# A change to a kernel

A Trainium2 kernel in Tile for eight cores. Each change is traced through the code before it is run; then its result is given, and at the end why.

## The inputs

From the reference program:

~~~python
D_MODEL = 2048
BATCH = 1
SEQ = 256
DEPTH = 2
GRID_W = 64
CTX_LEN = 256
HEAD_DIM = 128
AXIS_DIM = HEAD_DIM // 2
N_Q_HEADS = 8
N_KV_HEADS = 2
ATTN_W = N_Q_HEADS * HEAD_DIM
KV_W = N_KV_HEADS * HEAD_DIM
CONV_W = D_MODEL - ATTN_W
SHORT_K = 3
KV_LO = ATTN_W
KV_HI = ATTN_W + 2 * KV_W
EVEN_IN_W = KV_HI + 3 * CONV_W
HYENA_W = D_MODEL
FILTER_BANDS = 16
FILTER_EMB = 1 + 2 * FILTER_BANDS
FILTER_HIDDEN = 64
FILTER_MOD_SHIFT = 0.05
D_FF = 4 * D_MODEL
ROPE_THETA = 10000.0
Q_BLOCK = 128
EPS = 1e-6
N_EVEN = (DEPTH + 1) // 2
N_ODD = DEPTH // 2
LAST_CTX_READ = ((DEPTH - 1) // 2) * 2
kernel_name = 'hybrid_gqa_shortconv_hyena_dit'
~~~

The reference program's inputs, by name, type and shape, before any split over the cores:

~~~text
x: bfloat16 [1, 256, 2048]
c: bfloat16 [1, 2048]
ctx: bfloat16 [1, 256, 2048]
c_ctx: bfloat16 [2048]
mod_w: bfloat16 [2, 2048, 12288]
mod_b: bfloat16 [2, 12288]
norm_mix_g: bfloat16 [2, 2048]
norm_ffn_g: bfloat16 [2, 2048]
ffn_w1: bfloat16 [2, 2048, 8192]
ffn_w2: bfloat16 [2, 8192, 2048]
ev_w_in: bfloat16 [1, 2048, 4608]
ev_q_norm: bfloat16 [1, 128]
ev_k_norm: bfloat16 [1, 128]
ev_conv_w: bfloat16 [1, 3, 1024]
ev_w_out: bfloat16 [1, 2048, 2048]
od_w_in: bfloat16 [1, 2048, 6144]
od_conv_w: bfloat16 [1, 3, 6144]
od_conv_b: bfloat16 [1, 6144]
od_f_w1: bfloat16 [1, 33, 64]
od_f_b1: bfloat16 [1, 64]
od_f_freq: bfloat16 [1, 64]
od_f_w2: bfloat16 [1, 64, 64]
od_f_b2: bfloat16 [1, 64]
od_f_w3: bfloat16 [1, 64, 4096]
od_f_decay: bfloat16 [1, 4096]
od_skip: bfloat16 [1, 2048]
od_w_out: bfloat16 [1, 2048, 2048]
final_g: bfloat16 [2048]
~~~

## The kernel

This version passes the check below. Parts that the changes do not touch are left out, as marked.

~~~python
import math
from contextlib import ExitStack
import numpy as np
import ml_dtypes
import concourse.bass as bass
from concourse import mybir
ALL = ("core_a", "core_b", "hbm")
BF = mybir.dt.bfloat16
F32 = mybir.dt.float32
ACT = mybir.ActivationFunctionType
OP = mybir.AluOpType
AX = mybir.AxisListType
GROUPS = [list(range(8))]
EPS = 1e-6
D = 2048
# ... lines 16 to 27 left out
def _constants():
# ... lines 29 to 37 left out
    COS = np.zeros((128, n), np.float32)
    SIN = np.zeros((128, n), np.float32)
    for p in range(128):
        a, b, i = p // 64, (p // 32) % 2, p % 32
        COS[p] = cos[:, a * 32 + i]
        SIN[p] = sin[:, a * 32 + i] * (-1.0 if b == 0 else 1.0)
# ... lines 44 to 46 left out
    ident = np.eye(128, dtype=np.float32)
# ... lines 48 to 73 left out
def _body(tc, nc, ins, outs):
# ... lines 75 to 78 left out
    pid = nc.sync.partition_id()
    sy, V, A_, G_, T_ = nc.sync, nc.vector, nc.scalar, nc.gpsimd, nc.tensor
    es = ExitStack()
    with es:
        P = es.enter_context(tc.sbuf_pool(name="persist", bufs=1))
        MW = es.enter_context(tc.sbuf_pool(name="modw", bufs=7))
        PS = es.enter_context(tc.psum_pool(name="psum", bufs=1))
        TMP = es.enter_context(tc.sbuf_pool(name="tmp", bufs=2))
        def bank(i):
            return PS.tile([128, 512], F32, name=f"bk{i}", tag=f"bk{i}")
        def bankb(i):
            return PS.tile([128, 1024], BF, name=f"bkb{i}", tag=f"bk{i}")
        def rsqrt_mean(out, ss, n):
            c = out.shape[1]
            x = TMP.tile([128, c], F32, name=f"rx{c}", tag=f"rx{c}")
            xh = TMP.tile([128, c], F32, name=f"rh{c}", tag=f"rh{c}")
            t = TMP.tile([128, c], F32, name=f"rt{c}", tag=f"rt{c}")
            yi = TMP.tile([128, c], mybir.dt.int32, name=f"ry{c}", tag=f"ry{c}")
            V.tensor_scalar(x[:], ss, 1.0 / n, EPS, OP.mult, OP.add)
            V.tensor_scalar(yi[:], x[:].bitcast(mybir.dt.int32), -0.5, 0x5F3759DF, OP.mult, OP.add)
            V.tensor_scalar(xh[:], x[:], -0.5, None, OP.mult)
            y = yi[:].bitcast(F32)
            for it in range(2):
                if c == 1:
                    V.tensor_scalar(t[:], y, y, xh[:], OP.mult, OP.mult)
                else:
                    V.tensor_tensor(t[:], y, y, OP.mult)
                    V.tensor_tensor(t[:], t[:], xh[:], OP.mult)
                V.scalar_tensor_tensor(out if it == 1 else y, t[:], 1.5, y, OP.add, OP.mult)
        def gather(dst, src, stream):
            with tc.collective(replica_groups=GROUPS, shared_outs=[dst], sems=1, stream=stream) as cc:
                inc = cc.remote_dma_broadcast_einops(dst, src, remote_sem=cc.sems[0], repeat="R p f -> S p R f")
                cc.wait_inc(cc.sems[0], inc, acquire=[dst])
        def alltoall(dst, src, stream):
            with tc.collective(replica_groups=GROUPS, shared_outs=[dst], sems=1, stream=stream) as cc:
                inc = cc.remote_dma_broadcast_einops(dst, src, remote_sem=cc.sems[0], rearrange="R p S f -> S p R f")
                cc.wait_inc(cc.sems[0], inc, acquire=[dst])
        STR = ("A", "B")
# ... lines 117 to 137 stand in the diff
            for i in range(4):
                tl = MW.tile([128, 4, 256], BF, name="modw", tag="modw")
                sy.dma_start(out=tl[:], in_=modv[l][:, i * 4 : (i + 1) * 4, bass.ds(pid * 256 + ch * D, 256)])
                tls.append(tl)
            return tls
        startup = ExitStack()
        ST = startup.enter_context(tc.sbuf_pool(name="startup", bufs=1))
        x_sb = ST.tile([128, 2, D], BF, name="x_sb")
        c_sb = ST.tile([128, 2, D], BF, name="c_sb")
        hall = ST.tile([128, 16, 512], BF, name="hall")
        def load_rows(t_, n_):
            v_ = ins[n_][0].rearrange("(t p) d -> p t d", p=128)
            for tt in range(2):
                for q in range(2):
                    sy.dma_start(out=t_[:, tt, q * 1024 : (q + 1) * 1024], in_=v_[:, tt, q * 1024 : (q + 1) * 1024])
        load_rows(x_sb, "x")
        mw_sh = load_mod(0, 0)
        mw_sc = load_mod(0, 1)
        load_rows(c_sb, "ctx")
        win = P.tile([128, 16, 6, 128], BF, name="win", tag="win")
        winv = ins["ev_w_in"][0].rearrange("(k p) f -> p k f", p=128)
        kvh = pid // 4
        offs = [pid * 128, pid * 128 + 1536, pid * 128 + 2560, pid * 128 + 3584, kvh * 128 + 1024, kvh * 128 + 1280]
        def load_win(j):
            for i in range(4):
                sy.dma_start(
                    out=win[:, i * 4 : (i + 1) * 4, j, :],
# ... lines 165 to 178 stand in the diff
        COS, SIN = ropec[:, 0:256], ropec[:, 256:512]
        PERM = ropec[:, 512:640]
        IDS = f32c[:, 0:128]
        FT = f32c[0:33, 128:384]
        NTN = f32c[:, 384:386]
        ones_bf = P.tile([128, 128], BF, name="ones_bf")
        V.memset(ones_bf[:], 1.0)
        ones_f = P.tile([128, 128], F32, name="ones_f")
        V.memset(ones_f[:], 1.0)
        pcol = bankb(0)
        T_.transpose(pcol[:, 0:32], crow[:], ident[0:32, 0:32])
# ... lines 190 to 192 left out
        A_.activation(sg[:], ccol[:], ACT.Exp, scale=-1.0)
        V.tensor_scalar(sg[:], sg[:], 1.0, None, OP.add)
        V.reciprocal(sg[:], sg[:])
        sc_bf = P.tile([128, 16, 2], BF, name="sc_bf")
        V.tensor_tensor(
            sc_bf[:].rearrange("p k w -> p w k"),
            ccol[:].rearrange("p (w k) -> p w k", w=2),
# ... lines 200 to 219 stand in the diff
                    T_.matmul(
                        out_ap_fn(m),
                        tls[k // 4][:, k % 4, m * 128 : (m + 1) * 128],
                        sc_bf[:, k, 0:nw],
                        start=(k == 0 and m == 0 and not inner),
                        stop=(k == 15 and m == 1 and not inner),
# ... lines 226 to 244 stand in the diff
        V.scalar_tensor_tensor(tmp0[:], v0[:, 1, :, :], 1.0, bc2(MODB(0, 1)), OP.add, OP.add)
        V.tensor_tensor(mine0[:, 1, :, :], v0[:, 0, :, :], bc2(MODB(0, 0)), OP.add)
        V.tensor_tensor(mine0[:, 0, :, :], tmp0[:], bc2(GMIX(0)), OP.mult)
# ... lines 248 to 292 stand in the diff
                    T_.matmul(
                        pv[:, tt * 128 : (tt + 1) * 128],
                        hall[:, kt, tt * 128 : (tt + 1) * 128],
                        win[:, kt, 5, :],
                        start=(kt == 0 and tt == 0),
                        stop=(kt == 15 and tt == 3),
                    )
# ... lines 300 to 306 stand in the diff
        qf = ST.tile([128, 256], F32, name="qf")
        qg = ST.tile([128, 256], F32, name="qg")
# ... lines 309 to 321 stand in the diff
            IDS.unsqueeze(1).to_broadcast([128, 4, 128]),
# ... lines 323 to 360 stand in the diff
            V.tensor_scalar(mx[:], mx[:], rqs[:, h : h + 1], -1.0, OP.mult, OP.mult)
            pe_ = ST.tile([128, 512], BF, name="pe_", tag="pe_", bufs=2)
            sm = TMP.tile([128, 1], F32, name="sm", tag="sm")
            A_.activation(pe_[:], pS[h][:], ACT.Exp, bias=mx[:], scale=rqs[:, h : h + 1], accum_out=sm[:])
            pes.append(pe_)
            sms.append(sm)
        gatt = []
        for h in range(2):
            V.reciprocal(sms[h][:], sms[h][:])
            V.tensor_scalar(pes[h][:], pes[h][:], sms[h][:], None, OP.mult)
            for st in range(4):
                T_.transpose(pT[h][:, st * 128 : (st + 1) * 128], pes[h][:, st * 128 : (st + 1) * 128], ident)
            PT = ST.tile([128, 4, 128], BF, name="PT", tag="PT", bufs=2)
            if h == 0:
                V.tensor_copy(PT[:], pT[h][:, 0:512].rearrange("p (a b) -> p a b", a=4))
# ... lines 376 to 382 stand in the diff
            ap_ = ST.tile([128, 128], BF, name="attp", tag="attp", bufs=2)
            (A_.copy if h == 0 else V.tensor_copy)(ap_[:], po[h][:, 0:128])
# ... lines 385 to 391 stand in the diff
        G_.memset(gu[:], 0.0)
        csb = ST.tile([128, 256], F32, name="csb")
# ... lines 394 to 402 stand in the diff
        gather(gconv[:], cvp[:], STR[0])
        startup.close()
        FW = es.enter_context(tc.sbuf_pool(name="ffnw", bufs=1))
        def mods_mm(pm, tiles, col, inner=False):
            matvec(lambda m: pm[:, col + m : col + m + 1], tiles, 1, inner)
        def mods_out(pm, l, chunks, col):
            n = len(chunks)
            sb = P.tile([128, n, 2], F32, name=f"mods{l}_{chunks[0]}")
            c0 = l * 6 + chunks[0]
# ... lines 412 to 418 stand in the diff
        def scale_col(sc, g, name):
            a = P.tile([128, 2], F32, name=name)
            V.scalar_tensor_tensor(a[:], sc, 1.0, g, OP.add, OP.mult)
            return a
        def load_kt(dst, src, n, step):
            for i in range(0, n, step):
                sy.dma_start(out=dst[:, i : i + step], in_=src[:, i : i + step])
        def load_w1(l, ks):
            v1 = ins["ffn_w1"][l].rearrange("(k p) f -> p k f", p=128)
            ts = []
            for k in ks:
                t = FW.tile([128, 1024], BF, name="w1", tag="w1", bufs=16)
                for q in range(2):
                    sy.dma_start(out=t[:, q * 512 : (q + 1) * 512], in_=v1[:, k, q * 512 : (q + 1) * 512])
                ts.append(t)
            return ts
        def load_w2(l, ks):
            v2 = ins["ffn_w2"][l].rearrange("(k p) f -> p k f", p=128)
            ts = []
            for k in ks:
                t = FW.tile([128, D], BF, name="w2", tag="w2", bufs=8)
                for q in range(4):
                    sy.dma_start(out=t[:, q * 512 : (q + 1) * 512], in_=v2[:, k, q * 512 : (q + 1) * 512])
                ts.append(t)
            return ts
        def split_stat(dst, src):
            V.tensor_copy(dst[:, 0:1], src)
            V.tensor_tensor(dst[:, 1:2], src, dst[:, 0:1], OP.subtract)
        def send_normed(xin, h, A, SH, tag, b):
            sl = slice(h * 128, (h + 1) * 128)
            pay = P.tile([128, 260], BF, name=f"pay{tag}{h}", tag="pay", bufs=3)
            V.tensor_copy(pay[:, 0:258].rearrange("p (m c) -> p m c", m=2)[:, :, 128], SH)
            s2 = TMP.tile([128, 2, 128], BF, name="s2", tag="s2")
            V.tensor_tensor(s2[:], xin[:, :, sl], xin[:, :, sl], OP.mult)
            for m in range(2):
                A_.activation(pay[:, m * 129 : m * 129 + 128], xin[:, m, sl], ACT.Copy, scale=A[:, m : m + 1])
            pst = bank(b)
            for m in range(2):
                T_.matmul(pst[:, 0:1], s2[:, m, :], ones_bf[:, 0:1], start=(m == 0), stop=(m == 1))
            split_stat(pay[:, 258:260], pst[:, 0:1])
            g = P.tile([128, 8, 260], BF, name=f"g{tag}{h}", tag=f"g{h}", bufs=3)
            gather(g[:], pay[:], STR[h])
            return g
# ... lines 462 to 468 left out
        def row_scale_b(dg, tag, h, b):
            prb = bank(b)
# ... lines 471 to 474 left out
        def proj_kt(pts, w, g, kt, n, nk=16):
            R, m = kt // 2, kt % 2
# ... lines 477 to 485 left out
        def ffn1_evict(pts, rb, h):
            h1 = P.tile([128, 8, 128], BF, name=f"h1_{h}", tag=f"h1_{h}")
            for j, n in enumerate((3, 3, 2)):
                src = pts[j][:, 0 : n * 129].rearrange("p (a c) -> p a c", a=n)
# ... lines 490 to 508 left out
        def ffn2_evict(pts, h, l):
            pr = P.tile([128, 8, 256], BF, name=f"pr{h}", tag=f"pr{h}")
            for j in range(4):
                dst = pr[:, j * 2 : j * 2 + 2, :]
                src = pts[j][:].rearrange("p (s f) -> p s f", s=2)
# ... lines 514 to 517 left out
        def reduce_add(rr, xin, xout, G, h, b):
            sl = slice(h * 128, (h + 1) * 128)
            pt = bank(b)
# ... lines 521 to 547 left out
        sy.dma_start(out=fw[0:33, 0:64], in_=ins["od_f_w1"][0])
        sy.dma_start(out=fw[:, 64:128], in_=ins["od_f_w2"][0])
# ... lines 550 to 561 left out
        sy.dma_start(out=skb[:], in_=ins["od_skip"][0:1, :].to_broadcast([128, 256]))
# ... lines 563 to 569 left out
        gx = []
        pw = [bank(0), bank(1)]
        for h in range(2):
            sl = slice(h * 128, (h + 1) * 128)
            for part in range(2):
                for m in range(2):
                    ms = slice(m * 128, (m + 1) * 128)
                    for R in range(8):
                        T_.matmul(
                            pw[h][:, ms],
                            wout[:, R if part == 0 else 8 + R, ms],
                            gatt[h][:, R, :] if part == 0 else gconv[:, R, sl],
                            start=(part == 0 and m == 0 and R == 0),
                            stop=(part == 1 and m == 1 and R == 7),
                        )
        for h in range(2):
            sl = slice(h * 128, (h + 1) * 128)
            for m in range(2):
                V.scalar_tensor_tensor(
                    x1[:, m, sl], pw[h][:, m * 128 : (m + 1) * 128], G1_0[:, m : m + 1], xres[:, m, sl], OP.mult, OP.add
                )
            gx.append(send_normed(x1, h, A2_0, SH2_0, "f0", 2 if h == 0 else 4))
        fw1f = P.tile([33, 64], F32, name="fw1f")
        fw2f = P.tile([64, 64], F32, name="fw2f")
        fw3f = TMP.tile([64, 512], F32, name="fw3f", tag="u1", bufs=1)
        fq = P.tile([64, 1], F32, name="fq")
        adec = TMP.tile([128, 512], F32, name="adec", tag="u0", bufs=1)
        wd = TMP.tile([128, 2, 512], BF, name="wd", tag="u2", bufs=1)
        filt = P.tile([128, 2, 2, 256], BF, name="filt")
        MAGIC = 1.5 * 2.0**23
        def sine_layer(ps, bcol, name):
            y = P.tile([64, 256], F32, name=name + "y", tag="hfy")
            kk = P.tile([64, 256], F32, name=name + "k", tag="hfk")
            o = P.tile([64, 256], F32, name=name + "o", tag=name)
            V.tensor_scalar(y[:], ps, bcol, fq[:], OP.add, OP.mult)
            V.tensor_scalar(kk[:], y[:], MAGIC, None, OP.add)
            V.tensor_scalar(kk[:], kk[:], MAGIC, None, OP.subtract)
            V.tensor_tensor(y[:], y[:], kk[:], OP.subtract)
            A_.activation(o[:], y[:], ACT.Sin, scale=2 * math.pi * (1 - 1e-7))
            return o
# ... lines 610 to 616 stand in the diff
        hf = []
# ... lines 618 to 628 stand in the diff
            V.scalar_tensor_tensor(
                filt[:, tt, :, :].rearrange("p s f -> p (s f)"), wd[:, tt, :], 0.05, pfl[:], OP.add, OP.mult
            )
        w1 = load_w1(0, range(0, 6))
        mt10 = load_mod(1, 0)
        w1 += load_w1(0, range(6, 11))
        mt11 = load_mod(1, 1)
        w1 += load_w1(0, range(11, 16))
        pA = [bank(i) for i in (0, 1, 2)]
        pB = [bank(i) for i in (3, 4, 5)]
        wf = lambda kt, M: w1[kt][:, M * 128 : (M + 1) * 128]
        dgs = [row_scale_a(gx[0], 0), row_scale_a(gx[1], 1)]
# ... lines 641 to 655 left out
        lagged(
            lambda k: proj_kt(pA, wf, gx[0], k, 8),
            lambda k: proj_kt(pB, wf, gx[1], k, 8),
# ... lines 659 to 668 left out
        sy.dma_start(out=bfc[:, 128:1664], in_=bf_d[:, 128:1664])
        sy.dma_start(out=bfc[:, 1664:], in_=bf_d[:, 1664:])
# ... lines 671 to 678 left out
        odout = P.tile([128, 16, 256], BF, name="odout", tag="wout")
# ... lines 680 to 692 left out
        for b, dst, fa, ba, skip in ((0, Kr, C, C1, True), (1, Ks, S, S1n, False)):
            pK = bank(b)
            for kt in range(2):
                o = pK[:, kt * 256 : (kt + 1) * 256]
                for tt in range(2):
                    T_.matmul(o, fa[:, tt, kt * 128 : (kt + 1) * 128], filt[:, tt, 0, :], start=(tt == 0), stop=False)
                for tt in range(2):
                    T_.matmul(o, ba[:, tt, kt * 128 : (kt + 1) * 128], filt[:, tt, 1, :], start=False, stop=(tt == 1))
            o2 = pK[:].rearrange("p (a b) -> p a b", a=2)
            if skip:
                V.tensor_tensor(dst[:], o2, skb[:].unsqueeze(1).to_broadcast([128, 2, 256]), OP.add)
            else:
                A_.copy(dst[:], o2)
        x2 = P.tile([128, 2, 256], F32, name="x2", tag="xx", bufs=2)
        gh = []
        for h in range(2):
            reduce_add(rrs[h], x1, x2, G2_0, h, (2, 3)[h])
            gh.append(send_normed(x2, h, A1_1, SH1_1, "h", (4, 5)[h]))
        pmC = bank(6)
        pbuf = P.tile([128, 6, 258], F32, name="pbuf")
        G_.memset(pbuf[:, :, 0:1], 0.0)
        G_.memset(pbuf[:, :, 257:258], 0.0)
        od = P.tile([128, 6, 256], F32, name="od", tag="S2")
        dgh = [row_scale_a(gh[0], 0), row_scale_a(gh[1], 1)]
        pA = [bank(0), bank(1)]
        pB = [bank(2), bank(3)]
        order = (2, 3, 4, 5, 0, 1)
        wo = lambda kt, M: odin[:, kt, order[M] // 2, (order[M] % 2) * 128 : (order[M] % 2 + 1) * 128]
        for h, pts in ((0, pA), (1, pB)):
# ... lines 722 to 725 left out
            for j in range(2):
                src = pts[j][:, 0:387].rearrange("p (a c) -> p a c", a=3)
                t1 = TMP.tile([128, 3, 128], F32, name="t1", tag="t1")
                shc = TMP.tile([128, 3], F32, name="shc", tag="shc")
                V.tensor_copy(shc[:], src[:, :, 128])
                V.tensor_tensor(t1[:], src[:, :, 0:128], rbh[:].unsqueeze(1).to_broadcast([128, 3, 128]), OP.mult)
                for q in range(3):
# ... lines 733 to 750 stand in the diff
        for tt in range(2):
            for m in range(2):
                T_.transpose(
                    puT[:, tt * 256 + m * 128 : tt * 256 + (m + 1) * 128], ub[:, m, tt * 128 : (tt + 1) * 128], ident
                )
        uT = P.tile([128, 2, 256], BF, name="uT", tag="hf1")
        V.tensor_copy(uT[:], puT[:, 0:512].rearrange("p (a b) -> p a b", a=2))
        pUr, pUs = bank(5), bank(7)
        for dst, mat in ((pUr, C), (pUs, S)):
            for kt in range(2):
                for tt in range(2):
                    T_.matmul(
                        dst[:, kt * 256 : (kt + 1) * 256],
                        mat[:, tt, kt * 128 : (kt + 1) * 128],
                        uT[:, tt, :],
                        start=(tt == 0),
                        stop=(tt == 1),
                    )
        Ur = TMP.tile([128, 2, 256], BF, name="Ur", tag="u0", bufs=1)
        Us = TMP.tile([128, 2, 256], BF, name="Us", tag="u1", bufs=1)
        V.tensor_copy(Ur[:], pUr[:].rearrange("p (a b) -> p a b", a=2))
        A_.copy(Us[:], pUs[:].rearrange("p (a b) -> p a b", a=2))
        ya = TMP.tile([128, 2, 256], BF, name="ya", tag="u2", bufs=1)
        yb = TMP.tile([128, 2, 256], BF, name="yb", tag="u3", bufs=1)
        Yc = P.tile([128, 2, 256], BF, name="Yc", tag="hfy")
        Ysn = P.tile([128, 2, 256], BF, name="Ysn", tag="hfk")
        ya2 = TMP.tile([128, 2, 256], BF, name="ya2", tag="u4", bufs=1)
        yb2 = TMP.tile([128, 2, 256], BF, name="yb2", tag="u5", bufs=1)
        V.tensor_tensor(ya[:], Ur[:], Kr[:], OP.mult)
        V.tensor_tensor(ya2[:], Ur[:], Ks[:], OP.mult)
        V.tensor_tensor(yb[:], Us[:], Ks[:], OP.mult)
# ... lines 782 to 792 stand in the diff
            sl = slice(h * 128, (h + 1) * 128)
            py = bank((0, 1)[h])
            for m in range(2):
                o = py[:, m * 128 : (m + 1) * 128]
                for kt in range(2):
                    T_.matmul(o, Yc[:, kt, m * 128 : (m + 1) * 128], Ci[:, kt, sl], start=(kt == 0), stop=False)
                for kt in range(2):
                    T_.matmul(o, Ysn[:, kt, m * 128 : (m + 1) * 128], Si[:, kt, sl], start=False, stop=(kt == 1))
            V.tensor_tensor(ypay[h][:], py[:, 0:256].rearrange("p (m t) -> p m t", m=2), od[:, 0:2, sl], OP.mult)
            gather(gy[h][:], ypay[h][:].rearrange("p m t -> p (m t)"), STR[h])
        mods_mm(pmC, mt14, 4)
        m1b = mods_out(pmC, 1, [2, 3, 4], 0)
        G1_1, SH2_1 = m1b[:, 0, :], m1b[:, 1, :]
        A2_1 = scale_col(m1b[:, 2, :], GFFN(1), "A2_1")
# ... lines 807 to 827 stand in the diff
        pB = [bank(i) for i in (3, 4, 5)]
        pmB1 = pA[2]
        def hook_rs1():
            rbs.extend([row_scale_b(dgs[0], "f1", 0, 6), row_scale_b(dgs[1], "f1", 1, 6)])
            mods_mm(pmB1, mt15, MC, True)
        wg = lambda kt, M: w1b[kt][:, M * 128 : (M + 1) * 128]
        lagged(
            lambda k: proj_kt(pA, wg, gx[0], k, 8), lambda k: proj_kt(pB, wg, gx[1], k, 8), 16, 4, {6: hook_rs1}
        )
        m15 = mods_out(pmB1, 1, [5], MC)
        G2_1 = m15[:, 0, :]
        h1s = [ffn1_evict(pA, rbs[0], 0), ffn1_evict(pB, rbs[1], 1)]
        p2A = [bank(i) for i in (6, 0, 1, 2)]
        p2B = [bank(i) for i in (7, 3, 4, 5)]
# ... lines 842 to 847 stand in the diff
            s2 = TMP.tile([128, 2, 128], BF, name="s2", tag="s2")
# ... lines 849 to 855 stand in the diff
            pxt = bankb((4, 5)[h])
            for m in range(2):
                T_.transpose(pxt[:, m * 128 : (m + 1) * 128], xf[:, m, :], ident)
            pay = P.tile([128, 258], BF, name=f"fin{h}", tag="pay", bufs=3)
            split_stat(pay[:, 256:258], pst[:, 0:1])
# ... lines 861 to 866 stand in the diff
            ot = P.tile([128, 8, 256], BF, name=f"ot{h}", tag=f"pr{h}")
            V.tensor_scalar(ot[:], gf[:, :, 0:256], st[:], None, OP.mult)
            ov = outs[0][0, sl, :].rearrange("p (r f) -> p r f", r=8)
            sy.dma_start(out=ov, in_=ot[:])
~~~

## The check

Each version is built for the chip and then run in the instruction-level simulator with its race detector on. The run must end, and the outputs must be finite and agree with the reference within bounds. A version can fail by a data race, a semaphore race, a deadlock, NaN or inf, wrong values, a read of memory that it has not written, or a refusal by the build. The simulator fills memory that was never written with NaN and refuses most reads of bytes that still belong to an earlier tile. Tile gives a tile its slot at its first write; tiles of one tag take their slots in the order in which the code first writes them, while other ready work may be reordered; a deadlock over slots is found when the kernel is built.

## Change 1, to the kernel above

~~~diff
--- before.py
+++ after.py
@@ -117,21 +117,23 @@
         bfc = P.tile([128, NBF], BF, name="bfc")
         ident = bfc[:, 0:128]
         crow = P.tile([32, 128], BF, name="crow")
+        rowsE = P.tile([32, 256], BF, name="rowsE")
+        rowsL = P.tile([32, 256], BF, name="rowsL")
         rowsA = P.tile([32, 128], BF, name="rowsA")
-        rows256 = P.tile([32, 256], BF, name="rows256")
         sy.dma_start(out=crow[0:16, :], in_=ins["c"][0].rearrange("(k p) -> k p", p=128))
         sy.dma_start(out=crow[16:32, :], in_=ins["c_ctx"][:].rearrange("(k p) -> k p", p=128))
         A_.dma_start(out=bfc[:, 0:128], in_=bf_d[:, 0:128])
+        V.memset(rowsE[:], 0.0)
         V.memset(rowsA[:], 0.0)
-        V.memset(rows256[:], 0.0)
+        V.memset(rowsL[:], 0.0)
         pida = nc.scalar.partition_id()
         A_.dma_start(
-            out=rows256[0:12, :],
+            out=rowsE[0:12, :],
             in_=ins["mod_b"][:, :].rearrange("l (c f) -> (l c) f", c=6)[:, bass.ds(pida * 256, 256)],
         )
-        A_.dma_start(out=rows256[12:14, :], in_=ins["norm_mix_g"][:, :])
-        A_.dma_start(out=rowsA[0:1, :], in_=ins["ev_q_norm"][:, :])
-        A_.dma_start(out=rowsA[1:2, :], in_=ins["ev_k_norm"][:, :])
+        A_.dma_start(out=rowsE[12:14, :], in_=ins["norm_mix_g"][:, :])
+        A_.dma_start(out=rowsE[14:15, 0:128], in_=ins["ev_q_norm"][:, :])
+        A_.dma_start(out=rowsE[14:15, 128:256], in_=ins["ev_k_norm"][:, :])
         modv = ins["mod_w"][:, :, :].rearrange("l (k p) f -> l p k f", p=128)
         def load_mod(l, ch):
             tls = []
@@ -165,14 +167,28 @@
                     in_=winv[:, i * 4 : (i + 1) * 4, bass.ds(offs[j], 128)],
                 )
         load_win(4)
-        load_win(5)
+        load_win(0)
         ropec = ST.tile([128, 640], F32, name="ropec")
         sy.dma_start(out=ropec[:], in_=f32_d[:, 0:640])
         f32c = P.tile([128, 386], F32, name="f32c")
         sy.dma_start(out=f32c[:], in_=f32_d[:, 640:1026])
-        load_win(0)
+        load_win(5)
         load_win(1)
         load_win(3)
+        sy.dma_start(out=rowsA[0:3, :], in_=ins["ev_conv_w"][0])
+        sy.dma_start(out=rowsA[3:4, 0:64], in_=ins["od_f_b1"][:, :])
+        sy.dma_start(out=rowsA[4:5, 0:64], in_=ins["od_f_freq"][:, :])
+        sy.dma_start(out=rowsA[5:6, 0:64], in_=ins["od_f_b2"][:, :])
+        sy.dma_start(
+            out=rowsL[0:9, :],
+            in_=ins["od_conv_w"][0].rearrange("t (s f) -> (t s) f", s=3)[:, bass.ds(pid * 256, 256)],
+        )
+        sy.dma_start(
+            out=rowsL[9:12, :],
+            in_=ins["od_conv_b"][0].rearrange("(s f) -> s f", s=3)[:, bass.ds(pid * 256, 256)],
+        )
+        sy.dma_start(out=rowsL[12:14, :], in_=ins["norm_ffn_g"][:, :])
+        sy.dma_start(out=rowsL[14:15, :], in_=ins["final_g"][:].unsqueeze(0))
         load_win(2)
         xo = P.tile([128, 2, 256], BF, name="xo", tag="pay", bufs=3)
         sy.dma_start(out=xo[:], in_=ins["x"][0].rearrange("(t p) d -> p t d", p=128)[:, :, bass.ds(pid * 256, 256)])
@@ -200,20 +216,6 @@
             sg[:].rearrange("p (w k) -> p w k", w=2),
             OP.mult,
         )
-        A_.dma_start(out=rowsA[2:5, :], in_=ins["ev_conv_w"][0])
-        A_.dma_start(out=rows256[14:16, :], in_=ins["norm_ffn_g"][:, :])
-        A_.dma_start(out=rows256[16:17, :], in_=ins["final_g"][:].unsqueeze(0))
-        A_.dma_start(
-            out=rows256[17:26, :],
-            in_=ins["od_conv_w"][0].rearrange("t (s f) -> (t s) f", s=3)[:, bass.ds(pida * 256, 256)],
-        )
-        A_.dma_start(
-            out=rows256[26:29, :],
-            in_=ins["od_conv_b"][0].rearrange("(s f) -> s f", s=3)[:, bass.ds(pida * 256, 256)],
-        )
-        A_.dma_start(out=rowsA[5:6, 0:64], in_=ins["od_f_b1"][:, :])
-        A_.dma_start(out=rowsA[6:7, 0:64], in_=ins["od_f_freq"][:, :])
-        A_.dma_start(out=rowsA[7:8, 0:64], in_=ins["od_f_b2"][:, :])
         def matvec(out_ap_fn, tls, nw, inner=False):
             for k in range(16):
                 for m in range(2):
@@ -226,19 +228,54 @@
                     )
         pm0 = bank(2)
         v0 = pm0[:, 0:8].rearrange("p (c m w) -> p c m w", c=2, m=2)
-        matvec(lambda m: v0[:, 0, m, :], mw_sh, 2)
-        matvec(lambda m: v0[:, 1, m, :], mw_sc, 2)
-        col2 = P.tile([128, 2, 32], F32, name="col2")
+        colE = P.tile([128, 2, 16], F32, name="colE")
         pcol2 = bankb(1)
         for m in range(2):
-            T_.transpose(pcol2[:, m * 32 : m * 32 + 32], rows256[:, m * 128 : (m + 1) * 128], ident[0:32, 0:32])
-        T_.transpose(pcol2[:, 64:96], rowsA[:], ident[0:32, 0:32])
-        V.tensor_copy(col2[:], pcol2[:, 0:64].rearrange("p (m r) -> p m r", m=2))
-        colA = P.tile([128, 32], F32, name="colA")
-        V.tensor_copy(colA[:], pcol2[:, 64:96])
-        MODB = lambda l, ch: col2[:, :, l * 6 + ch]
-        GMIX = lambda l: col2[:, :, 12 + l]
-        GFFN = lambda l: col2[:, :, 14 + l]
+            T_.transpose(pcol2[:, m * 32 : m * 32 + 32], rowsE[:, m * 128 : (m + 1) * 128], ident[0:32, 0:32])
+        V.tensor_copy(colE[:], pcol2[:, 0:64].rearrange("p (m r) -> p m r", m=2)[:, :, 0:16])
+        MODB = lambda l, ch: colE[:, :, l * 6 + ch]
+        GMIX = lambda l: colE[:, :, 12 + l]
+        GQ, GK = colE[:, 0, 14:15], colE[:, 1, 14:15]
+        ss4 = P.tile([128, 4], F32, name="ss4")
+        r4 = P.tile([128, 4], F32, name="r4")
+        xT = [[None] * 4 for _ in range(2)]
+        xrs = [ST.tile([128, D], BF, name=f"xr{i}", tag=f"xr{i % 2}") if i < 2 else None for i in range(4)]
+        def square(i, src, eng):
+            acc = ss4[:, i : i + 1]
+            if eng == "act":
+                A_.activation(xrs[i][:], src, ACT.Square, accum_out=acc)
+            else:
+                V.scalar_tensor_tensor(xrs[i][:], src, 1.0, src, OP.mult, OP.mult, accum_out=acc)
+        def transposes(w, g):
+            pt = bankb(((3, 4, 5, 6), (7, 0, 1, 2))[w][g])
+            for q in range(4):
+                kt = g * 4 + q
+                for tt in range(2):
+                    T_.transpose(
+                        pt[:, q * 256 + tt * 128 : q * 256 + (tt + 1) * 128],
+                        xrs[w * 2 + tt][:, kt * 128 : (kt + 1) * 128],
+                        ident,
+                    )
+            xT[w][g] = pt
+        def evict(w, g, eng):
+            for q in range(4):
+                kt = g * 4 + q
+                R, m = kt // 2, kt % 2
+                dst = hall[:, kt, w * 256 : (w + 1) * 256]
+                srcp = xT[w][g][:, q * 256 : (q + 1) * 256]
+                sc, sh = all0v[:, R, 0, m, w : w + 1], all0v[:, R, 1, m, w : w + 1]
+                if eng == "dve":
+                    V.tensor_scalar(dst, srcp, sc, sh, OP.mult, OP.add)
+                else:
+                    A_.activation(dst, srcp, ACT.Identity, bias=sh, scale=sc)
+        for tt in range(2):
+            square(tt, x_sb[:, tt, :], "act")
+            rsqrt_mean(r4[:, tt : tt + 1], ss4[:, tt : tt + 1], D)
+            V.tensor_scalar(xrs[tt][:], x_sb[:, tt, :], r4[:, tt : tt + 1], None, OP.mult)
+        matvec(lambda m: v0[:, 0, m, :], mw_sh, 2)
+        for g in range(4):
+            transposes(0, g)
+        matvec(lambda m: v0[:, 1, m, :], mw_sc, 2)
         mine0 = P.tile([128, 2, 2, 2], F32, name="mine0")
         tmp0 = P.tile([128, 2, 2], F32, name="tmp0")
         bc2 = lambda a: a.unsqueeze(2).to_broadcast([128, 2, 2])
@@ -248,45 +285,29 @@
         all0 = P.tile([128, 8, 8], F32, name="all0")
         gather(all0[:], mine0[:].rearrange("p t m w -> p (t m w)"), STR[0])
         all0v = all0[:].rearrange("p r (t m w) -> p r t m w", t=2, m=2)
-        ss4 = P.tile([128, 4], F32, name="ss4")
-        r4 = P.tile([128, 4], F32, name="r4")
-        xrs = []
-        for w, src in enumerate((x_sb, c_sb)):
-            for tt in range(2):
-                i = w * 2 + tt
-                xr = ST.tile([128, D], BF, name=f"xr{i}", tag=f"xr{i % 2}")
-                if i == 3:
-                    V.scalar_tensor_tensor(
-                        xr[:], src[:, tt, :], 1.0, src[:, tt, :], OP.mult, OP.mult, accum_out=ss4[:, i : i + 1]
-                    )
-                else:
-                    A_.activation(xr[:], src[:, tt, :], ACT.Square, accum_out=ss4[:, i : i + 1])
-                rsqrt_mean(r4[:, i : i + 1], ss4[:, i : i + 1], D)
-                V.tensor_scalar(xr[:], src[:, tt, :], r4[:, i : i + 1], None, OP.mult)
-                xrs.append(xr)
-            for g in range(4):
-                pt = bankb(((3, 4, 5, 6), (7, 0, 1, 2))[w][g])
-                for q in range(4):
-                    kt = g * 4 + q
-                    for tt in range(2):
-                        T_.transpose(
-                            pt[:, q * 256 + tt * 128 : q * 256 + (tt + 1) * 128],
-                            xrs[w * 2 + tt][:, kt * 128 : (kt + 1) * 128],
-                            ident,
-                        )
-                for q in range(4):
-                    kt = g * 4 + q
-                    R, m = kt // 2, kt % 2
-                    dst = hall[:, kt, w * 256 : (w + 1) * 256]
-                    srcp = pt[:, q * 256 : (q + 1) * 256]
-                    sc, sh = all0v[:, R, 0, m, w : w + 1], all0v[:, R, 1, m, w : w + 1]
-                    if g % 2 == 0:
-                        V.tensor_scalar(dst, srcp, sc, sh, OP.mult, OP.add)
-                    else:
-                        A_.activation(dst, srcp, ACT.Identity, bias=sh, scale=sc)
-        pk, pv, pq, puc, pb_ = bank(3), bank(4), bank(5), bank(6), bank(7)
-        for kt in range(16):
-            T_.matmul(pk[:], win[:, kt, 4, :], hall[:, kt, :], start=(kt == 0), stop=(kt == 15))
+        for i in (2, 3):
+            xrs[i] = ST.tile([128, D], BF, name=f"xr{i}", tag=f"xr{i % 2}")
+        square(2, c_sb[:, 0, :], "act")
+        square(3, c_sb[:, 1, :], "dve")
+        rsqrt_mean(r4[:, 2:4], ss4[:, 2:4], D)
+        for tt in range(2):
+            V.tensor_scalar(xrs[2 + tt][:], c_sb[:, tt, :], r4[:, 2 + tt : 3 + tt], None, OP.mult)
+        for g in range(4):
+            transposes(1, g)
+        evict(0, 0, "act")
+        evict(0, 1, "act")
+        evict(0, 2, "dve")
+        evict(0, 3, "act")
+        evict(1, 0, "dve")
+        evict(1, 1, "act")
+        evict(1, 2, "dve")
+        evict(1, 3, "dve")
+        pk, pv, pq, pb_ = bank(3), bank(4), bank(5), bank(7)
+        for g in range(4):
+            for kt in range(g * 4, g * 4 + 4):
+                T_.matmul(pk[:], win[:, kt, 4, :], hall[:, kt, :], start=(kt == 0), stop=(kt == 15))
+            for kt in range(g * 4, g * 4 + 4):
+                T_.matmul(pq[:, 0:256], win[:, kt, 0, :], hall[:, kt, 0:256], start=(kt == 0), stop=(kt == 15))
         def vmm(k0, k1):
             for kt in range(k0, k1):
                 for tt in range(4):
@@ -300,7 +321,7 @@
         kg = ST.tile([128, 512], F32, name="kg")
         sqk = ST.tile([128, 768], BF, name="sqk")
         A_.activation(sqk[:, 256:768], pk[:], ACT.Square)
-        A_.activation(kg[:], pk[:], ACT.Copy, scale=colA[:, 1:2])
+        A_.activation(kg[:], pk[:], ACT.Copy, scale=GK)
         v_sb = ST.tile([128, 4, 128], BF, name="v_sb")
         kf = ST.tile([128, 512], F32, name="kf")
         rt = ST.tile([128, 512], F32, name="rt")
@@ -309,13 +330,15 @@
         dgk = ST.tile([128, 4, 128], F32, name="dgk")
         rqk = P.tile([128, 6], F32, name="rqk")
         rqs = P.tile([128, 2], F32, name="rqs")
-        vmm(0, 6)
+        A_.activation(sqk[:, 0:256], pq[:, 0:256], ACT.Square)
+        A_.activation(qg[:], pq[:, 0:256], ACT.Copy, scale=GQ)
+        vmm(0, 2)
         pst = bank(0)
         for i in range(4):
             T_.matmul(pst[:, 2 + i : 3 + i], sqk[:, 256 + i * 128 : 384 + i * 128], ones_bf[:, 0:1], start=True, stop=True)
-        rsqrt_mean(rqk[:, 2:6], pst[:, 2:6], 128)
         prot = bank(2)
         T_.matmul(prot[:, 256:512], PERM, kg[:, 0:256], start=True, stop=True)
+        rsqrt_mean(rqk[:, 2:6], pst[:, 2:6], 128)
         G_.tensor_tensor(kg[:, 0:256], kg[:, 0:256], COS, OP.mult)
         V.tensor_tensor(
             dgk[:],
@@ -323,38 +346,36 @@
             rqk[:, 2:6].unsqueeze(2).to_broadcast([128, 4, 128]),
             OP.mult,
         )
-        vmm(6, 16)
-        prb = bank(1)
-        T_.matmul(prb[:], ones_f[:], dgk[:].rearrange("p a b -> p (a b)"), start=True, stop=True)
         V.tensor_tensor(rt[:, 256:512], prot[:, 256:512], SIN, OP.mult)
         V.tensor_tensor(rt[:, 256:512], rt[:, 256:512], kg[:, 0:256], OP.add)
-        for kt in range(16):
-            T_.matmul(pq[:, 0:256], win[:, kt, 0, :], hall[:, kt, 0:256], start=(kt == 0), stop=(kt == 15))
+        vmm(2, 4)
+        protq = bank(1)
+        T_.matmul(protq[:, 0:256], PERM, qg[:], start=True, stop=True)
+        G_.tensor_tensor(qg[:], qg[:], COS, OP.mult)
+        pstq = bank(0)
+        for i in range(2):
+            T_.matmul(pstq[:, i : i + 1], sqk[:, i * 128 : (i + 1) * 128], ones_bf[:, 0:1], start=True, stop=True)
+        prb = bank(6)
+        T_.matmul(prb[:], ones_f[:], dgk[:].rearrange("p a b -> p (a b)"), start=True, stop=True)
+        V.tensor_tensor(rt[:, 0:256], protq[:, 0:256], SIN, OP.mult)
+        V.tensor_tensor(qf[:], rt[:, 0:256], qg[:], OP.add)
         V.tensor_tensor(kf[:, 0:256], rt[:, 256:512], prb[:, 0:256], OP.mult)
         V.tensor_tensor(kf[:, 256:512], kg[:, 256:512], prb[:, 256:512], OP.mult)
-        A_.copy(v_sb[:], pv[:].rearrange("p (a b) -> p a b", a=4))
-        A_.activation(sqk[:, 0:256], pq[:, 0:256], ACT.Square)
-        A_.activation(qg[:], pq[:, 0:256], ACT.Copy, scale=colA[:, 0:1])
+        rsqrt_mean(rqk[:, 0:2], pstq[:, 0:2], 128)
+        V.tensor_scalar(rqs[:], rqk[:, 0:2], 128.0**-0.5, None, OP.mult)
+        vmm(4, 10)
         def ubc(j, dst, half, first, last):
             for kt in range(half * 8, half * 8 + 8):
                 T_.matmul(dst, win[:, kt, j, :], hall[:, kt, 0:256], start=(first and kt == 0), stop=(last and kt == 15))
-        ubc(1, puc[:, 0:256], 0, True, False)
-        pstq = bank(0)
-        for i in range(2):
-            T_.matmul(pstq[:, i : i + 1], sqk[:, i * 128 : (i + 1) * 128], ones_bf[:, 0:1], start=True, stop=True)
-        protq = bank(1)
-        T_.matmul(protq[:, 0:256], PERM, qg[:], start=True, stop=True)
-        G_.tensor_tensor(qg[:], qg[:], COS, OP.mult)
-        V.tensor_tensor(rt[:, 0:256], protq[:, 0:256], SIN, OP.mult)
-        V.tensor_tensor(qf[:], rt[:, 0:256], qg[:], OP.add)
-        rsqrt_mean(rqk[:, 0:2], pstq[:, 0:2], 128)
-        V.tensor_scalar(rqs[:], rqk[:, 0:2], 128.0**-0.5, None, OP.mult)
         pS = [bank(0), bank(2)]
         pT = [bankb(3), bankb(1)]
+        puc = bank(6)
         po = [bank(5), bank(4)]
         pes, sms, PTs = [], [], []
         for h in range(2):
             T_.matmul(pS[h][:], qf[:, h * 128 : (h + 1) * 128], kf[:], start=True, stop=True)
+        vmm(10, 16)
+        A_.copy(v_sb[:], pv[:].rearrange("p (a b) -> p a b", a=4))
         for h in range(2):
             mx = TMP.tile([128, 1], F32, name="mx", tag="mx")
             V.tensor_reduce(mx[:], pS[h][:], AX.X, OP.max)
@@ -376,7 +397,8 @@
             else:
                 A_.copy(PT[:], pT[h][:, 0:512].rearrange("p (a b) -> p a b", a=4))
             PTs.append(PT)
-            ubc(1, puc[:, 0:256], 1, False, False) if h == 0 else ubc(3, puc[:, 256:512], 0, False, False)
+            if h == 0:
+                ubc(1, puc[:, 0:256], 0, True, False)
         for h in range(2):
             for st in range(4):
                 T_.matmul(po[h][:, 0:128], v_sb[:, st, :], PTs[h][:, st, :], start=(st == 0), stop=(st == 3))
@@ -385,7 +407,18 @@
             ga = P.tile([128, 8, 128], BF, name=f"gatt{h}", tag=f"g{h}", bufs=3)
             gather(ga[:], ap_[:], STR[h])
             gatt.append(ga)
+        ubc(1, puc[:, 0:256], 1, False, False)
+        ubc(3, puc[:, 256:512], 0, False, False)
         ubc(3, puc[:, 256:512], 1, False, True)
+        col2 = P.tile([128, 2, 16], F32, name="col2")
+        colA = P.tile([128, 32], F32, name="colA")
+        pcol3 = bankb(1)
+        for m in range(2):
+            T_.transpose(pcol3[:, m * 32 : m * 32 + 32], rowsL[:, m * 128 : (m + 1) * 128], ident[0:32, 0:32])
+        T_.transpose(pcol3[:, 64:96], rowsA[:], ident[0:32, 0:32])
+        V.tensor_copy(col2[:], pcol3[:, 0:64].rearrange("p (m r) -> p m r", m=2)[:, :, 0:16])
+        V.tensor_copy(colA[:], pcol3[:, 64:96])
+        GFFN = lambda l: col2[:, :, 12 + l]
         ubc(2, pb_[:, 0:256], 0, True, False)
         ubc(2, pb_[:, 0:256], 1, False, True)
         gu = ST.tile([128, 258], F32, name="gu")
@@ -394,9 +427,9 @@
         A_.copy(csb[:], puc[:, 256:512])
         V.tensor_tensor(gu[:, 1:257], puc[:, 0:256], csb[:], OP.mult)
         cv = ST.tile([128, 256], F32, name="cv")
-        V.tensor_scalar(cv[:], gu[:, 0:256], colA[:, 2:3], None, OP.mult)
-        V.scalar_tensor_tensor(cv[:], gu[:, 1:257], colA[:, 3:4], cv[:], OP.mult, OP.add)
-        V.scalar_tensor_tensor(cv[:], gu[:, 2:258], colA[:, 4:5], cv[:], OP.mult, OP.add)
+        V.tensor_scalar(cv[:], gu[:, 0:256], colA[:, 0:1], None, OP.mult)
+        V.scalar_tensor_tensor(cv[:], gu[:, 1:257], colA[:, 1:2], cv[:], OP.mult, OP.add)
+        V.scalar_tensor_tensor(cv[:], gu[:, 2:258], colA[:, 2:3], cv[:], OP.mult, OP.add)
         cvp = ST.tile([128, 256], BF, name="cvp")
         V.tensor_tensor(cvp[:], cv[:], pb_[:, 0:256], OP.mult)
         gconv = P.tile([128, 8, 256], BF, name="gconv", tag="g0", bufs=3)
@@ -412,7 +445,7 @@
             V.tensor_tensor(
                 sb[:],
                 pm[:, col : col + 2 * n].rearrange("p (c m) -> p c m", m=2),
-                col2[:, :, c0 : c0 + n].rearrange("p m c -> p c m"),
+                colE[:, :, c0 : c0 + n].rearrange("p m c -> p c m"),
                 OP.add,
             )
             return sb
@@ -610,7 +643,7 @@
         V.tensor_copy(fw1f[:], fw[0:33, 0:64])
         V.tensor_copy(fw2f[:], fw[:, 64:128])
         V.tensor_copy(fw3f[:], fw3[:].rearrange("k s f -> k (s f)"))
-        V.tensor_scalar(fq[:], colA[0:64, 6:7], 1.0 / (2 * math.pi), None, OP.mult)
+        V.tensor_scalar(fq[:], colA[0:64, 4:5], 1.0 / (2 * math.pi), None, OP.mult)
         A_.activation(adec[:], dec[:].rearrange("p s f -> p (s f)"), ACT.Abs)
         for tt in range(2):
             A_.activation(wd[:, tt, :], adec[:], ACT.Exp, scale=NTN[:, tt : tt + 1])
@@ -618,11 +651,11 @@
         def filter_1():
             pf = bank(7)
             T_.matmul(pf[0:64, 0:256], fw1f[:], FT, start=True, stop=True)
-            hf.append(sine_layer(pf[0:64, 0:256], colA[0:64, 5:6], "hf1"))
+            hf.append(sine_layer(pf[0:64, 0:256], colA[0:64, 3:4], "hf1"))
         def filter_2():
             pf2 = bank(7)
             T_.matmul(pf2[0:64, 0:256], fw2f[:], hf[0][:], start=True, stop=True)
-            hf.append(sine_layer(pf2[0:64, 0:256], colA[0:64, 7:8], "hf2"))
+            hf.append(sine_layer(pf2[0:64, 0:256], colA[0:64, 5:6], "hf2"))
         def filter_3(tt):
             pfl = bank(7)
             T_.matmul(pfl[:], hf[1][:, tt * 128 : (tt + 1) * 128], fw3f[:], start=True, stop=True)
@@ -733,18 +766,23 @@
                     A_.activation(
                         pbuf[:, order[j * 3 + q], 1 + h * 128 : 129 + h * 128], t1[:, q, :], ACT.Identity, bias=shc[:, q : q + 1]
                     )
+            lo, hi = ((0, 127), (127, 256))[h]
+            for i in (2, 3, 4, 5, 0, 1):
+                s_, m = i // 2, i % 2
+                W = lambda t: col2[:, m, t * 3 + s_ : t * 3 + s_ + 1]
+                eng = G_ if i < 2 else V
+                A_.activation(
+                    od[:, i, lo:hi], pbuf[:, i, 1 + lo : 1 + hi], ACT.Identity, bias=col2[:, m, 9 + s_ : 10 + s_], scale=W(1)
+                )
+                eng.scalar_tensor_tensor(od[:, i, lo:hi], pbuf[:, i, lo:hi], W(0), od[:, i, lo:hi], OP.mult, OP.add)
+                eng.scalar_tensor_tensor(
+                    od[:, i, lo:hi], pbuf[:, i, 2 + lo : 2 + hi], W(2), od[:, i, lo:hi], OP.mult, OP.add
+                )
         mods_mm(pmC, mt12, 0)
         mods_mm(pmC, mt13, 2)
         mt14 = load_mod(1, 4)
         w1b += load_w1(1, range(8, 16))
         mt15 = load_mod(1, 5)
-        for s in (1, 2):
-            for m in range(2):
-                i = s * 2 + m
-                W = lambda t: col2[:, m, 17 + t * 3 + s : 18 + t * 3 + s]
-                A_.activation(od[:, i, :], pbuf[:, i, 1:257], ACT.Identity, bias=col2[:, m, 26 + s : 27 + s], scale=W(1))
-                V.scalar_tensor_tensor(od[:, i, :], pbuf[:, i, 0:256], W(0), od[:, i, :], OP.mult, OP.add)
-                V.scalar_tensor_tensor(od[:, i, :], pbuf[:, i, 2:258], W(2), od[:, i, :], OP.mult, OP.add)
         ub = P.tile([128, 2, 256], BF, name="ub", tag="hf2")
         V.tensor_tensor(ub[:], od[:, 2:4, :], od[:, 4:6, :], OP.mult)
         puT = bankb(4)
@@ -782,11 +820,6 @@
         V.tensor_tensor(Yc[:], ya[:], yb[:], OP.subtract)
         V.tensor_tensor(yb2[:], Us[:], Kr[:], OP.mult)
         V.tensor_tensor(Ysn[:], ya2[:], yb2[:], OP.add)
-        for m in range(2):
-            W = lambda t: col2[:, m, 17 + t * 3 : 18 + t * 3]
-            A_.activation(od[:, m, :], pbuf[:, m, 1:257], ACT.Identity, bias=col2[:, m, 26:27], scale=W(1))
-            for t, lo in ((0, 0), (2, 2)):
-                V.scalar_tensor_tensor(od[:, m, :], pbuf[:, m, lo : lo + 256], W(t), od[:, m, :], OP.mult, OP.add)
         ypay = [P.tile([128, 2, 128], BF, name=f"ypay{h}", tag="pay", bufs=3) for h in range(2)]
         gy = [P.tile([128, 8, 256], BF, name=f"gy{h}", tag=f"g{h}", bufs=3) for h in range(2)]
         for h in range(2):
@@ -807,21 +840,28 @@
         w2b = load_w2(1, range(8))
         x3 = P.tile([128, 2, 256], F32, name="x3", tag="xx", bufs=2)
         gx = []
-        for h in range(2):
+        pw = [bank(2), bank(3)]
+        def wout_mm(h, m):
+            ms = slice(m * 128, (m + 1) * 128)
+            for kt in range(16):
+                R, mm = kt // 2, kt % 2
+                T_.matmul(
+                    pw[h][:, ms], odout[:, kt, ms], gy[h][:, R, mm * 128 : (mm + 1) * 128], start=(kt == 0), stop=(kt == 15)
+                )
+        def res_add(h):
             sl = slice(h * 128, (h + 1) * 128)
-            pt = bank((2, 3)[h])
-            for m in range(2):
-                ms = slice(m * 128, (m + 1) * 128)
-                for kt in range(16):
-                    R, mm = kt // 2, kt % 2
-                    T_.matmul(
-                        pt[:, ms], odout[:, kt, ms], gy[h][:, R, mm * 128 : (mm + 1) * 128], start=(kt == 0), stop=(kt == 15)
-                    )
             for m in range(2):
                 V.scalar_tensor_tensor(
-                    x3[:, m, sl], pt[:, m * 128 : (m + 1) * 128], G1_1[:, m : m + 1], x2[:, m, sl], OP.mult, OP.add
-                )
-            gx.append(send_normed(x3, h, A2_1, SH2_1, "f1", (4, 5)[h]))
+                    x3[:, m, sl], pw[h][:, m * 128 : (m + 1) * 128], G1_1[:, m : m + 1], x2[:, m, sl], OP.mult, OP.add
+                )
+        wout_mm(0, 0)
+        wout_mm(0, 1)
+        res_add(0)
+        wout_mm(1, 0)
+        gx.append(send_normed(x3, 0, A2_1, SH2_1, "f1", 4))
+        wout_mm(1, 1)
+        res_add(1)
+        gx.append(send_normed(x3, 1, A2_1, SH2_1, "f1", 5))
         dgs = [row_scale_a(gx[0], 0), row_scale_a(gx[1], 1)]
         rbs = []
         pA = [bank(i) for i in (0, 1, 2)]
@@ -842,6 +882,7 @@
         lagged(lambda k: ffn2_k(p2A, w2b, h1s[0], k), lambda k: ffn2_k(p2B, w2b, h1s[1], k), 8, 2)
         rrs = [ffn2_evict(p2A, 0, 1), ffn2_evict(p2B, 1, 1)]
         x4 = P.tile([128, 2, 256], F32, name="x4", tag="xx", bufs=2)
+        gfs = []
         for h in range(2):
             sl = slice(h * 128, (h + 1) * 128)
             reduce_add(rrs[h], x3, x4, G2_1, h, (0, 1)[h])
@@ -849,7 +890,7 @@
             V.tensor_tensor(s2[:], x4[:, :, sl], x4[:, :, sl], OP.mult)
             xf = TMP.tile([128, 2, 128], BF, name="xf", tag="xf")
             for m in range(2):
-                A_.activation(xf[:, m, :], x4[:, m, sl], ACT.Copy, scale=col2[:, m, 16:17])
+                A_.activation(xf[:, m, :], x4[:, m, sl], ACT.Copy, scale=col2[:, m, 14:15])
             pst = bank((2, 3)[h])
             for m in range(2):
                 T_.matmul(pst[:, 0:1], s2[:, m, :], ones_bf[:, 0:1], start=(m == 0), stop=(m == 1))
@@ -861,6 +902,10 @@
             A_.copy(pay[:, 0:256], pxt[:, 0:256])
             gf = P.tile([128, 8, 258], BF, name=f"gf{h}", tag=f"g{h}", bufs=3)
             gather(gf[:], pay[:], STR[h])
+            gfs.append(gf)
+        for h in range(2):
+            sl = slice(h * 128, (h + 1) * 128)
+            gf = gfs[h]
             st = TMP.tile([128, 1], F32, name="st", tag="st")
             V.tensor_reduce(st[:], gf[:, :, 256:258], AX.XY, OP.add)
             rsqrt_mean(st[:], st[:], D)
~~~

### Trace

1. Hunks in order.
 - Rows: `rows256` splits into `rowsE` and `rowsL`, both [32,256]; `rowsA` is renumbered; the late rows move from the `A_` queue to `sy`.
 - Loads: `load_win(0)` and `load_win(5)` swap.
 - Columns: `colE` [128,2,16] comes early through bank 1; `col2` [128,2,16] and `colA` come late through `pcol3`, bank 1.
 - Norm: `square`, `transposes` and `evict` helpers; tags `xr0`/`xr1`, banks 3-6 and 7,0,1,2.
 - Projections: q interleaves with k (banks 3 and 5); `vmm` is cut 2/4/10/16; `protq` is bank 1, `prb` and then `puc` are bank 6.
 - Conv: indices into `colA` change; `od` is computed per half, with channels 0-1 on GpSimd.

2. Row maps. `rowsE`: mod_b in 0-11, norm_mix in 12-13, and row 14 holds q norm in columns 0:128 and k norm in 128:256. Transpose m puts columns m*128.. on partitions, so `GQ, GK = colE[:, 0, 14:15], colE[:, 1, 14:15]` are the two norms.
 `rowsL`: conv_w t*3+s in 0-8, conv_b 9+s in 9-11, norm_ffn in 12-13, final_g in 14. The readers are `t * 3 + s_`, `9 + s_`, `12 + l` and `14:15`; all agree, and the largest index 14 is below 16.
 `rowsA`: conv 0-2, b1 3, freq 4, b2 5. The readers are 0,1,2; `3:4`; `4:5`; `5:6`. Agreed. `mods_out` reads `colE` at l*6+chunk, at most 11.
 Are unwritten rows transposed? All three tiles are memset to 0.0 over 32 rows before the DMAs, so no NaN enters the transposes. Closed.

3. Do the row DMAs on `sy` use the right register? They use `pid` from `nc.sync.partition_id()`; the `A_` one uses `pida`. Each matches its queue.

4. Does the `modw` pool (bufs=7) lock up? `load_mod(0,0)` and `load_mod(0,1)` need 8 tiles, so the eighth load waits until `matvec(..., mw_sh, 2)` has read tile 0, and later `sy` loads queue behind it.
 That matvec needs `sc_bf`, from `crow` (first on `sy`). The TensorE work newly put before it is the `pcol2` transposes of `rowsE`, whose DMAs are on `A_`. VectorE work written before it needs `x_sb`, loaded by `load_rows(x_sb, "x")` ahead of the weights. Nothing there needs `c_sb` or `win`, which sit behind the blocked load. `transposes(0, g)` follows the sh matvec and needs only `x_sb`. No cycle.

5. `xr` slots, one each. `xrs[0]` and `xrs[1]` are written by `square`, overwritten by the scaling, and read by `transposes(0, 0..3)`. `xrs[2]` takes the `xr0` slot at `square(2, ...)`, after those transposes in the code. The transposes do not wait on the gather or on evictions. The chain closes.
 `rsqrt_mean(r4[:, 2:4], ss4[:, 2:4], D)` has c=2 and takes the tensor_tensor branch; `xh` is [128,2]. Shapes agree.

6. PSUM before projection. Bank 0: `pcol`, then xT[1][1]. Bank 1: `pcol2`, read by `colE`, then xT[1][2]. Bank 2: `pm0`, read into `tmp0`/`mine0`, then xT[1][3]. Banks 3-6: xT[0][0..3]. Bank 7: xT[1][0].
 Does `transposes(1,3)` wait on something behind it? It waits on the reads of `v0`, which need both matvecs; both are earlier in the code. Evictions wait on the gather `all0` and are all written before `pk`. The two `v0` matvecs each raise start at k=0, m=0. The Trainium skill's PSUM page says this clears bits and not data, so the finished shift columns survive the second start. Closed.

7. Evictions: w=0 g=0..3 and w=1 g=0..3 are each called once, filling `hall[:, 0..15, 0:512]` before `pk`, `pq` and `vmm` read it. For kt=0, R=0, m=0; for kt=15, R=7, m=1, within the 8 ranks of `all0v`. Complete.

8. Projection banks.
 - k in bank 3 and q in bank 5 alternate by groups of four kt, each with start at kt=0 and stop at 15. Different banks, so neither clears the other.
 - `vmm(0,2)`, `(2,4)`, `(4,10)`, `(10,16)` cover 0-15 once; `A_.copy(v_sb[:]...)` comes after the last.
 - Bank 0: `pst`, read by the rsqrt of 2:6; `pstq`, read by the rsqrt of 0:2; then `pS[0]`.
 - Bank 2: `prot`, read into `rt`; then `pS[1]`.
 - Bank 1: `protq`, read into `rt[:, 0:256]`; `pT[1]`; `pcol3`.
 - Bank 6: `prb`, read by both `kf` products; then `puc`, first written by `ubc(1, ..., 0, True, False)` in the h=0 softmax pass.
 - Bank 3: `pk` read by Square and Copy, then `pT[0]`. Banks 5 and 4: `pq` and `pv`, then `po`.
 Each release is written ahead of the next tile's first write. Closed.

9. `puc` halves share one bank. Order: ubc(1) half 0 with start, ubc(1) half 1, ubc(3) halves 0 and 1 without start, stop last. The start clears the whole bank, so the first ubc(3) matmul overwrites columns 256:512 and the rest accumulate. Correct sums.

10. In-place ropes: `protq` reads `qg` before `G_.tensor_tensor(qg...)`; the norm comes from `sqk[:, 0:256]`, taken from `pq`. `kg[:, 0:256]` follows the same pattern. `rqs` is written before `mx` uses it. All GpSimd operands are SBUF, as the skill's PSUM rule demands.

11. Halved convolution. For h=0, lo,hi=0,127: reads are pbuf 0:127, 1:128 and 2:129. Columns 1-128 are written in h=0 and column 0 is memset, so the highest read is 128. For h=1, 127,256: reads are 127:256, 128:257 and 129:258; column 257 is memset. `od` 0:127 and 127:256 meet without gap. The block follows both j trips, so all six channels exist. `ypay` for h=0 needs od column 127, written in h=1, long before.
 Is `G_.scalar_tensor_tensor` legal? `pbuf`, `W` and `od` are all fp32 in SBUF and the pointer scalar is [128,1]. The Trainium skill does not list that instruction for GpSimd, so this keeps some risk.

12. `od` carries tag "S2" and is now first written before the h=1 projection. No earlier holder of that tag is printed; the visible reads of the h=1 pass include `odin`, `gh`, `dgh` and `pbuf`. Nothing printed makes it wait on itself.

13. Tail. Bank 2 takes wout_mm(0,0) and (0,1), then `res_add(0)`; bank 3 takes (1,0); `send_normed(x3, 0, ...)` reads only the h=0 slice, bank 4; then (1,1), `res_add(1)`, bank 5. The second start in a bank follows a finished group. `gx` order and the `pay` tag order stay as before.

14. Final loop: `gf0` and `gf1` have tags `g0` and `g1`, on streams A and B; the second loop rebinds `sl` and `gf`. No buffer is shared, and gather order is unchanged. Growth in SBUF is about half a KiB before padding.

15. Weighing. No printed line gives an unordered access, unread slot or wrong index. The riskiest new access is the split convolution's edge read, closed by `((0, 127), (127, 256))[h]`. Left over are the GpSimd instruction and a possible hidden holder of "S2". The forecast is that the version passes.

Verdict before the run: it passes the check (chance of passing: 83 in 100).

### Result

The version was refused by the build.

~~~text
ValueError: I-2189: Engine Pool is invalid for TensorScalarPtr instruction. Must be DVE. A scalar_tensor_tensor runs only on the Vector engine (DVE), and the compiler refuses the program. Use nc.vector.scalar_tensor_tensor
~~~

## Trying a fix

Step 11 raised this instruction and left it open. The message's Pool is `G_`, and its TensorScalarPtr is `eng.scalar_tensor_tensor`, reached through `eng = G_ if i < 2 else V` for channels 0 and 1. Both calls need `V`, the only engine accepted; no other printed `G_` line issues this instruction.

~~~diff
--- before.py
+++ after.py
@@ -771,10 +771,9 @@
                 s_, m = i // 2, i % 2
                 W = lambda t: col2[:, m, t * 3 + s_ : t * 3 + s_ + 1]
-                eng = G_ if i < 2 else V
                 A_.activation(
                     od[:, i, lo:hi], pbuf[:, i, 1 + lo : 1 + hi], ACT.Identity, bias=col2[:, m, 9 + s_ : 10 + s_], scale=W(1)
                 )
-                eng.scalar_tensor_tensor(od[:, i, lo:hi], pbuf[:, i, lo:hi], W(0), od[:, i, lo:hi], OP.mult, OP.add)
-                eng.scalar_tensor_tensor(
+                V.scalar_tensor_tensor(od[:, i, lo:hi], pbuf[:, i, lo:hi], W(0), od[:, i, lo:hi], OP.mult, OP.add)
+                V.scalar_tensor_tensor(
                     od[:, i, lo:hi], pbuf[:, i, 2 + lo : 2 + hi], W(2), od[:, i, lo:hi], OP.mult, OP.add
                 )
~~~

All twelve channel passes of the split convolution now issue this instruction on the Vector engine, as the earlier version did, with the same operands and ranges. No tile, slot or semaphore is added. The build stopped early, so a second fault could still show: the earlier first write of `od` in slot "S2", or the reordered projection banks. The traced orders of both look closed, so a pass is likely. Chance of passing: 86 in 100.

The patched version was refused by the build.

~~~text
ValueError: Not enough space for pool "ffnw" with 64 kb per partition, max_allocated=0 in MemoryType.SB. There was 63.59375 kb per partition left
Pool allocated at kernel.py:438
~~~

### A second try, on top of the first

The Pool refusal is gone, so the first cause was right; it hid a space fault. Pool "ffnw" needs 64 KiB per partition: `w1` has 16 buffers of 2 KiB and `w2` has 8 of 4 KiB. Only 63.59375 KiB is left, which is 416 bytes short. The change replaces one `rows256` of 512 bytes by `rowsE` and `rowsL`, 512 bytes each, in the pool `P`, which stays open. `colE` and the smaller `col2` together equal the old `col2`. Without the extra 512 bytes, 64.09375 KiB would be left. A repair must free at least 416 bytes while `rowsL` is still loaded early. `rowsL` is last read by the `pcol3` transposes, long before `sine_layer` writes its `y` under tag "hfy", whose slot holds 1024 bytes. Sharing that slot costs nothing and leaves the startup pool unchanged.

~~~diff
--- before.py
+++ after.py
@@ -119,5 +119,5 @@
         crow = P.tile([32, 128], BF, name="crow")
         rowsE = P.tile([32, 256], BF, name="rowsE")
-        rowsL = P.tile([32, 256], BF, name="rowsL")
+        rowsL = P.tile([32, 256], BF, name="rowsL", tag="hfy")
         rowsA = P.tile([32, 128], BF, name="rowsA")
         sy.dma_start(out=crow[0:16, :], in_=ins["c"][0].rearrange("(k p) -> k p", p=128))
~~~

`rowsL` takes the "hfy" slot first; `y` of `filter_1` then waits for the `pcol3` transposes, which need nothing from the filter, and `Yc` comes later still. The slot keeps its 1024 bytes, so 512 bytes return and "ffnw" fits with 96 to spare. New risks are a left-out holder of "hfy" written before those transposes, which is unlikely, and a race or deadlock that neither refusal let the check reach. A pass is likely. Chance of passing: 86 in 100.

The patched version passed the check.

The runs bear out both repairs: after the first try the Pool refusal was gone and only the space fault was reported, and after the second "ffnw" fits and the check passes. The space repair was not run without the first one, and the version was not run on a chip. Both faults are cured. Given up is the placement of channels 0 and 1 on GpSimd. The second try called a left-out holder of "hfy" unlikely, which was a guess about left-out lines.

## Why change 1 failed

The engine of an instruction is a rule of its own, stated by the build: `scalar_tensor_tensor` exists only on the Vector engine, whatever the dtype and memory of its operands. Before the change both outer taps of every channel used `V`.

A second rule was broken behind it: pools open at the same time must fit in a partition together. `P` is open beside "ffnw", and the single `rows256` had kept `P` small enough.

On a chip. The build refuses this version, so no program exists and nothing reaches a chip.

The trace in hindsight. Step 11 came to the deciding line and asked the right question, "Is `G_.scalar_tensor_tensor` legal?". It answered with dtype, memory and scalar shape, which do not settle which engine owns an instruction, and left the rest as "some risk". Step 15 then forecast a pass with that question open.

The printed code gave warning: every other `scalar_tensor_tensor` is on `V`, while the printed `G_` compute calls of the passing kernel are only `memset` and `tensor_tensor`. The GPSIMD page of the Trainium skill names `memset` and `tensor_copy` as common operations and discusses `tensor_tensor`, `iota` and `tensor_reduce`. None of this is proof, yet it made the new call the only one without support.

Step 14's growth of "about half a KiB before padding" holds, but it was never set against the space left. The printed lines give the 64 KiB of "ffnw"; the total of `P` rests partly on left-out lines, so the fit was a risk to name, not one to pass over. Step 15 leaves it out, and ranks the split convolution's edge read as riskiest although step 11 had closed it.

To carry over. When a change moves an instruction to another engine, check that this engine accepts that exact instruction, apart from whether its operands are legal there; and when a change adds bytes to a pool that stays open, set them against the space left for every pool that is open beside it.
